# Two-layer transformer with grouped-query attention, neighbourhood attention, RWKV mixing and feed-forward blocks

A Trainium2 kernel in Tile, and a series of changes to it. Each change is traced through the code, then its result is given.

The kernel keeps activations as 128-partition feature tiles with tokens along the free dimension: columns 0 to 255 are a latent grid of 4 rows by 64 columns, and columns 256 to 511 are context. Each call of `gemm` runs on the TensorEngine as three matmuls per k tile over high and low parts of weights and activations, accumulated in PSUM and evacuated by the ScalarEngine and VectorEngine. A mixer computes three branches, `gqa`, `na` and `rwkv`, and `merge` adds them with a gate into `self.M`. The RWKV recurrence in `rwkv_chain` walks 8 chunks of 64 tokens in two directions and collects both directions in the one-bank tile `po`. Pools with tagged slots hold the SBUF and PSUM tiles, and the framework derives the waits between engines and DMAs from the tiles that each instruction reads and writes.

## The inputs

The reference program's inputs, by name, type and shape:

~~~text
x: float32 [1, 256, 1024]
c: float32 [1, 1024]
ctx: float32 [1, 256, 1024]
c_ctx: float32 [1024]
w_ada: float32 [2, 1024, 9216]
b_ada: float32 [2, 9216]
ffn1_wi: float32 [2, 1024, 5632]
ffn1_wo: float32 [2, 2816, 1024]
ffn2_wi: float32 [2, 1024, 5632]
ffn2_wo: float32 [2, 2816, 1024]
ln_g: float32 [2, 3, 1024]
ln_b: float32 [2, 3, 1024]
w_in: float32 [2, 1024, 7296]
att_q_gain: float32 [2, 64]
att_k_gain: float32 [2, 64]
rwkv_mu: float32 [2, 2, 1920]
rwkv_w0: float32 [2, 2, 512]
rwkv_w2: float32 [2, 2, 64, 512]
rwkv_a0: float32 [2, 2, 512]
rwkv_a2: float32 [2, 2, 64, 512]
rwkv_g2: float32 [2, 128, 512]
rwkv_k_k: float32 [2, 512]
rwkv_k_a: float32 [2, 512]
rwkv_r_k: float32 [2, 8, 64]
rwkv_gn_g: float32 [2, 512]
rwkv_gn_b: float32 [2, 512]
na_rpb: float32 [2, 8, 15, 31]
w_branch: float32 [2, 3, 512, 1024]
w_out: float32 [2, 1024, 1024]
~~~

## The kernel

This version passes the check below. Parts that the changes do not touch are left out, as marked.

~~~python
import math
from contextlib import ExitStack
import concourse.bass as bass
import concourse.tile as tile
from concourse import mybir
F32 = mybir.dt.float32
F32R = mybir.dt.float32r
AF = mybir.ActivationFunctionType
ALU = mybir.AluOpType
AX = mybir.AxisListType
PSUM = bass.MemoryType.PSUM
P = 128
D = 1024
KD = 8
SEQ = 256
CTX = 256
NT = SEQ + CTX
FF = 2816
KF = 22
DEPTH = 2
HD = 64
NH = 8
C = 64
NCH = NT // C
GRID_W = 64
NA_KH = 8
NA_KW = 16
ALPHA = (2 * DEPTH) ** 0.25
LN_EPS = 1e-5
RMS_EPS = 1e-6
GN_EPS = 64e-5
KAPPA = -0.5 * math.exp(-0.5)
LAT = slice(0, SEQ)
CTXS = slice(SEQ, NT)
FULL = slice(0, NT)
HALVES = [LAT, CTXS]
NEG = -1.0e30
ORDER = ([4, 5, 6, 7, 0, 1, 2, 3], [7, 6, 5, 4, 3, 2, 1, 0])
T_Q, T_K, T_V, T_R, T_RK, T_RV, T_WD, T_AD, T_GD, T_NQ, T_NK, T_NV, T_G = (
    0, 4, 5, 6, 10, 14, 18, 19, 20, 21, 25, 29, 33)
class Program:
    def __init__(self, tc, A):
        self.tc = tc
        self.nc = tc.nc
        self.A = A
        self.bgq = []
        self.dbg = {}
    def setup(self, ctx):
        tc, nc, A = self.tc, self.nc, self.A
        self.const = ctx.enter_context(tc.tile_pool(name="const", bufs=1))
        self.pers = ctx.enter_context(tc.tile_pool(name="pers", bufs=8))
        self.wp = ctx.enter_context(tc.tile_pool(name="wp", bufs=2))
        self.ps = ctx.enter_context(tc.tile_pool(name="ps", bufs=2, space=PSUM))
        c = self.const
        def cload(name, shape):
            t = c.tile(shape, F32, name="c_" + name)
            nc.sync.dma_start(out=t, in_=A[name])
            return t
        cvec = cload("cvec", [P, KD, 2])
        self.sel = cload("sel", [P, 4])
        self.cs = c.tile([P, KD, 32], F32, name="cs")
        nc.vector.memset(self.cs, 0.0)
        nc.scalar.activation(out=self.cs[:, :, 0:2], in_=cvec, func=AF.Silu)
        self.bada = cload("bada", [P, DEPTH, 9, KD])
        self.lng = cload("lngb", [P, DEPTH, 3, 2, KD])
        self.ident = cload("ident", [P, P])
        self.ones = c.tile([P, P], F32, name="ones")
        nc.vector.memset(self.ones, 1.0 / D)
        self.mhalf = c.tile([P, 8], F32, name="mhalf")
# ... lines 70 to 74 left out
    def mixer_consts(self):
# ... lines 76 to 79 left out
        def cload(name, shape):
            t = c.tile(shape, F32, name="c_" + name)
            nc.sync.dma_start(out=t, in_=A[name])
            return t
# ... lines 84 to 86 left out
        self.lnhalf = c.tile([P, 1], F32, name="lnhalf")
# ... lines 88 to 92 left out
        self.c0 = c.tile([P, DEPTH, 15], F32, name="c0")
        nc.vector.tensor_tensor(out=self.c0, in0=self.mu[:, :, :, 0], in1=self.mu[:, :, :, 1], op=ALU.add)
        nc.vector.tensor_scalar(out=self.c0, in0=self.c0, scalar1=-1.0, scalar2=1.0, op0=ALU.mult, op1=ALU.add)
        self.wah = c.tile([P, DEPTH, 4, 4], F32, name="wah")
        nc.vector.tensor_scalar_mul(self.wah, rp[:, :, 0:4, :], 0.5)
        self.ka2 = c.tile([P, DEPTH, 4], F32, name="ka2")
        nc.vector.tensor_scalar(out=self.ka2, in0=rp[:, :, 5, :], scalar1=-1.0, scalar2=2.0, op0=ALU.mult, op1=ALU.add)
    def ada_pieces(self, l, i):
        nc = self.nc
        st = {}
        def piece(kt):
            if kt == 0:
                st["p"] = self.ps.tile([P, 512], F32, tag="aux", name="ps_ada", bufs=3)
            raw = self.wp.tile([P, 1024], F32, tag="raw", name="raw", bufs=3)
# ... lines 107 to 112 left out
            if kt == KD - 1:
                rows = self.tmp.tile([P, 512], F32, tag="adarow", name="rows", bufs=1)
                nc.vector.tensor_copy(rows, st["p"])
                p2 = self.ps.tile([P, 4, 2, 2], F32, tag="aux", name="ps_ada2", bufs=3)
                for cb in range(4):
                    nc.tensor.matmul(p2[:, cb], rows[:, 128 * cb:128 * cb + 128], self.sel, start=True, stop=True)
                m = self.const.tile([P, KD, 2], F32, name=f"mod{l}_{i}")
# ... lines 120 to 126 left out
    def bg(self, n):
        while n > 0 and self.bgq:
            self.bgq.pop(0)()
            n -= 1
    def bg_all(self):
        self.bg(len(self.bgq))
    def mod_first(self, l):
        g = self.const.tile([P, KD, 2], F32, name="mg_first")
        self.nc.vector.tensor_scalar_add(g, self.mod[l, 1], 1.0)
        return g, self.mod[l, 0]
    def mod_next(self, l, i, ln):
        nc = self.nc
        lg = self.lng[:, ln[0], ln[1], 0, :].unsqueeze(2).to_broadcast([P, KD, 2])
        lb = self.lng[:, ln[0], ln[1], 1, :].unsqueeze(2).to_broadcast([P, KD, 2])
        s1 = self.const.tile([P, KD, 2], F32, name=f"ms{l}_{i}")
        nc.vector.tensor_scalar_add(s1, self.mod[l, i + 1], 1.0)
        g = self.const.tile([P, KD, 2], F32, name=f"mg{l}_{i}")
        b = self.const.tile([P, KD, 2], F32, name=f"mb{l}_{i}")
        nc.vector.tensor_tensor(out=g, in0=s1, in1=lg, op=ALU.mult)
        nc.vector.tensor_tensor(out=b, in0=s1, in1=lb, op=ALU.mult)
        nc.vector.tensor_tensor(out=b, in0=b, in1=self.mod[l, i], op=ALU.add)
        return g, b
    def gate(self, l, i):
        g = self.const.tile([P, KD, 2], F32, name=f"gt{l}_{i}")
        self.nc.vector.tensor_scalar_mul(g, self.mod[l, i], 0.5 / ALPHA)
        return g
    def wload(self, src, n, hp=None, eng="av"):
        nc = self.nc
        raw = self.wp.tile([P, 1024], F32, tag="raw", name="raw", bufs=3)
        if hp is None:
            hi = self.wp.tile([P, 1024], F32R, tag="whi", name="whi")
            lo = self.wp.tile([P, 1024], F32R, tag="wlo", name="wlo")
        else:
            hi = hp.tile([P, 1024], F32R, tag="xwhi", name="whi", bufs=1)
            lo = hp.tile([P, 1024], F32R, tag="xwlo", name="wlo", bufs=1)
# ... lines 162 to 170 left out
    def gemm(self, pt, w, xh, xl, first=True, last=True):
        nc = self.nc
        wh, wl = w
        n = len(xh)
        for k in range(n):
            nc.tensor.matmul(pt, wh[:, k, :], xh[k], start=first and k == 0, stop=False)
            nc.tensor.matmul(pt, wh[:, k, :], xl[k], start=False, stop=False)
            nc.tensor.matmul(pt, wl[:, k, :], xh[k], start=False, stop=last and k == n - 1)
    def split(self, hi, lo, src):
        nc = self.nc
        nc.scalar.activation(out=hi, in_=src, func=AF.Copy)
        nc.vector.tensor_tensor(out=lo, in0=src, in1=hi.bitcast(F32), op=ALU.subtract)
    def new_u(self):
        self.uh = [self.pers.tile([P, NT], F32R, tag="uh", name="uh") for _ in range(KD)]
        self.ul = [self.pers.tile([P, NT], F32R, tag="ul", name="ul") for _ in range(KD)]
    def modulate(self, k, h, src, g, b):
        nc = self.nc
        t = 0 if h.start == 0 else 1
        u = self.tmp.tile([P, SEQ], F32, tag="u", name="u")
        nc.vector.tensor_scalar(out=u, in0=src, scalar1=g[:, k, t:t + 1], scalar2=b[:, k, t:t + 1],
                                op0=ALU.mult, op1=ALU.add)
        self.split(self.uh[k][:, h], self.ul[k][:, h], u)
    def load_x(self, m, full):
        xr = self.tmp.tile([P, NT], F32, tag="xr", name="xr")
        self.nc.sync.dma_start(out=xr[:, full], in_=self.xsrc[m][:, full])
        return xr
    def residual(self, m, pt, xr, h, gate):
        t = 0 if h.start == 0 else 1
        self.nc.vector.scalar_tensor_tensor(out=self.z[m][:, h], in0=pt[:, h], scalar=gate[:, m, t:t + 1],
                                            in1=xr[:, h], op0=ALU.mult, op1=ALU.add)
    def stats_add(self, m, full):
        nc = self.nc
        if m == 1:
            self.zs = self.tmp.tile([P, NT], F32, tag="zs", name="zs", bufs=1)
            nc.gpsimd.tensor_tensor(out=self.zs[:, full], in0=self.z[0][:, full], in1=self.z[1][:, full], op=ALU.add)
        elif 1 < m < KD - 1:
            nc.gpsimd.tensor_tensor(out=self.zs[:, full], in0=self.zs[:, full], in1=self.z[m][:, full], op=ALU.add)
    def rstd(self, sqs, n, cols, scale, eps):
        nc = self.nc
        w = cols.shape[1]
        pt = self.ps.tile([P, 4, 2], F32, tag="aux", name="ps_ss", bufs=3)
# ... lines 212 to 214 left out
        r = self.tmp.tile([P, 4, 2], F32, tag="rs", name="rs")
# ... lines 216 to 219 left out
        bc = self.ps.tile([P, n * P], F32, tag="aux", name="ps_bc", bufs=3)
# ... lines 221 to 226 left out
    def layer_norm(self, l, ln, h, nxt, dst):
        nc, z = self.nc, self.z
        pm = self.ps.tile([P, SEQ], F32, tag="aux", name="ps_mean", bufs=3)
# ... lines 230 to 232 left out
        for k in range(KD):
            nc.vector.tensor_tensor(out=z[k][:, h], in0=z[k][:, h], in1=pm, op=ALU.subtract)
            sq = self.tmp.tile([P, SEQ], F32, tag="sq", name="sq", bufs=3)
            nc.scalar.activation(out=sq, in_=z[k][:, h], func=AF.Square)
            sqs.append(sq)
            if k == 0:
                pt = self.ps.tile([P, 4, 2], F32, tag="aux", name="ps_ss", bufs=3)
# ... lines 240 to 242 left out
        r = self.tmp.tile([P, 2], F32, tag="rs", name="rs")
        nc.vector.tensor_scalar_add(r, pt[:, 0:2, 0], LN_EPS / (ALPHA * ALPHA))
        nc.gpsimd.tensor_tensor(out=r, in0=r, in1=self.mhalf[:, 0:2], op=ALU.pow)
        bc = self.ps.tile([P, SEQ], F32, tag="aux", name="ps_bc", bufs=3)
# ... lines 247 to 249 left out
        for k in range(KD):
# ... lines 251 to 253 left out
            xn = self.tmp.tile([P, SEQ], F32, tag="xn", name="xn")
            nc.gpsimd.tensor_scalar(out=xn, in0=z[k][:, h], scalar1=self.lng[:, l, ln, 0, k:k + 1],
                                    scalar2=self.lng[:, l, ln, 1, k:k + 1], op0=ALU.mult, op1=ALU.add)
            nc.sync.dma_start(out=dst[k][:, h], in_=xn)
    def norm_all(self, l, ln, halves, nxt, final=None):
        if final is None:
            dst = self.tc.dram_tile([KD, P, NT], F32, name=f"xd{l}_{ln}")
        else:
            dst = final
        if nxt is not None:
            self.new_u()
        for h in halves:
            self.layer_norm(l, ln, h, nxt, dst)
        self.xsrc = dst
    def ffn(self, l, which, halves, nxt_fn, nbg, final=None):
# ... lines 269 to 272 left out
        with ExitStack() as ctx:
            self.tmp = ctx.enter_context(self.tc.tile_pool(name=f"ft{l}{which}", bufs=2))
            hp = ctx.enter_context(self.tc.tile_pool(name=f"fh{l}{which}", bufs=KF))
            hh, hl = [], []
            for m in range(KF):
                wg = self.wload(wi[m, 0], 1024)
                wu = self.wload(wi[m, 1], 1024)
                pg = self.ps.tile([P, NT], F32, tag="mm", name="ps_g")
                pu = self.ps.tile([P, NT], F32, tag="mm", name="ps_u")
# ... lines 282 to 286 left out
                sg = self.tmp.tile([P, NT], F32, tag="sg", name="sg")
                nc.scalar.activation(out=sg[:, full], in_=pg[:, full], func=AF.Silu)
                nc.vector.tensor_tensor(out=sg[:, full], in0=pu[:, full], in1=sg[:, full], op=ALU.mult)
                a = hp.tile([P, NT], F32R, tag="hh", name="hh")
                b = hp.tile([P, NT], F32R, tag="hl", name="hl")
# ... lines 292 to 300 left out
            for m in range(KD):
                pt = self.ps.tile([P, NT], F32, tag="mm", name="ps_o")
                self.z[m] = self.pers.tile([P, NT], F32, tag="z", name="z")
                xr = self.load_x(m, full)
                parts = halves if m == KD - 1 else [full]
                def chunk(a, b, e=None):
                    return self.wload(wo[m, :, a:b].rearrange("p k c -> p (k c)"), (b - a) * P, e)
                def use(w, a, b, h):
                    self.gemm(pt[:, h], w, [t[:, h] for t in hh[a:b]], [t[:, h] for t in hl[a:b]], a == 0, b == KF)
# ... lines 310 to 321 left out
    def start(self):
        nc = self.nc
        self.new_u()
        with self.tc.tile_pool(name="t0", bufs=2) as self.tmp:
            self.bgq += self.ada_pieces(0, 0) + self.ada_pieces(0, 1)
            self.bg_all()
            g, b = self.mod_first(0)
            for h in HALVES:
                for k in range(KD):
                    xr = self.tmp.tile([P, SEQ], F32, tag="x0", name="x0", bufs=8)
                    nc.sync.dma_start(out=xr, in_=self.A["xT"][k][:, h])
                    self.modulate(k, h, xr, g, b)
    def proj(self, tile_i, full, split_halves=False, eng="av"):
        w = self.wload(self.A["w_in"][self.l, tile_i], 1024, eng=eng)
        pt = self.ps.tile([P, NT], F32, tag="mm", name="ps_p")
        for h in ([LAT, CTXS] if split_halves and full == FULL else [full]):
            self.gemm(pt[:, h], w, [t[:, h] for t in self.uh], [t[:, h] for t in self.ul])
        return pt
    def transpose4(self, src, dst, n=4):
        nc = self.nc
        pt = self.ps.tile([P, 4, P], F32, tag="aux", name="ps_t", bufs=3)
        for b in range(n):
            nc.tensor.transpose(pt[:, b, :], src[:, P * b:P * b + P], self.ident)
        nc.scalar.activation(out=dst[:, 0:n, :], in_=pt[:, 0:n, :], func=AF.Copy)
    def new_y(self):
        yh = [self.yp.tile([P, NT], F32R, tag="yh", name="yh") for _ in range(4)]
        yl = [self.yp.tile([P, NT], F32R, tag="yl", name="yl") for _ in range(4)]
        return yh, yl
    def attend(self, y, ct, qs, kks, vt, vcol, queries, keys, bias):
# ... lines 351 to 353 left out
        po = self.ps.tile([P, SEQ], F32, tag="aux", name="ps_o", bufs=3)
        for p in range(2):
            rows = slice(HD * p, HD * p + HD)
            pts = self.mp.tile([P, 4, SEQ], F32, tag="pts", name="pts")
            for qb in range(2):
                sp = self.ps.tile([P, NT], F32, tag="aux", name="ps_s", bufs=3)
                nc.tensor.matmul(sp[:, :nk], qs[rows, q0 + P * qb:q0 + P * qb + P], kks[p][rows, keys],
                                 start=True, stop=True)
                mx = self.mp.tile([P, 2], F32, tag="mx", name="mx", bufs=4)
                pr = self.mp.tile([P, NT], F32, tag="pr", name="pr")
                if bias is not None:
                    bt = self.mp.tile([P, SEQ], F32, tag="bias", name="bias")
                    self.bias_tile(bt, 2 * ct + p, qb)
                    sb = self.mp.tile([P, NT], F32, tag="sb", name="sb")
                    nc.vector.scalar_tensor_tensor(out=sb[:, 0:SEQ], in0=sp[:, 0:SEQ], scalar=0.125, in1=bt,
                                                   op0=ALU.mult, op1=ALU.add)
                    nc.scalar.activation(out=sb[:, SEQ:NT], in_=sp[:, SEQ:NT], func=AF.Copy, scale=0.125)
                    src, sc = sb, 1.0
                else:
                    src, sc = sp, 0.125
                nc.vector.tensor_reduce(out=mx[:, 0:1], in_=src[:, :nk], axis=AX.X, op=ALU.max)
                nc.vector.tensor_scalar_mul(mx[:, 0:1], mx[:, 0:1], -sc)
                nc.scalar.activation(out=pr[:, :nk], in_=src[:, :nk], func=AF.Exp, scale=sc, bias=mx[:, 0:1],
                                     accum_out=mx[:, 1:2])
                nc.vector.reciprocal(out=mx[:, 1:2], in_=mx[:, 1:2])
                nc.vector.tensor_scalar_mul(pr[:, :nk], pr[:, :nk], mx[:, 1:2])
                pt = self.ps.tile([P, 4, P], F32, tag="aux", name="ps_t", bufs=3)
                for b in range(nkb):
                    nc.tensor.transpose(pt[:, b, :], pr[:, P * b:P * b + P], self.ident)
                if qb == 0:
                    nc.scalar.activation(out=pts[:, 0:nkb, 0:P], in_=pt[:, 0:nkb, :], func=AF.Copy)
                else:
                    nc.vector.tensor_copy(pts[:, 0:nkb, P:SEQ], pt[:, 0:nkb, :])
            for b in range(nkb):
                nc.tensor.matmul(po[rows, :], vt[:, k0 // P + b, vcol[p]], pts[:, b, :],
                                 start=(b == 0), stop=(b == nkb - 1))
        self.split(y[0][ct][:, queries], y[1][ct][:, queries], po)
    def bias_tile(self, bt, h, qb):
        nc = self.nc
        raw = self.mp.tile([P, SEQ], F32, tag="braw", name="braw")
        nc.sync.dma_start(out=raw, in_=self.A["rpbT"][self.l, h, qb])
        nc.gpsimd.tensor_tensor(out=bt, in0=raw, in1=self.namask[:, qb, :], op=ALU.add)
    def rms(self, pt, full, gain):
        nc = self.nc
        n = (full.stop - full.start) // P
        raw = self.mp.tile([P, NT], F32, tag="sb", name="rms_raw")
        nc.scalar.activation(out=raw[:, full], in_=pt[:, full], func=AF.Copy)
        sq = self.mp.tile([P, NT], F32, tag="pr", name="rms_sq")
        nc.scalar.activation(out=sq[:, full], in_=pt[:, full], func=AF.Square)
        bc = self.rstd([sq], n, self.hsel, 1.0 / HD, RMS_EPS)
        out = self.mp.tile([P, NT], F32, tag="qk", name="qk", bufs=6)
        nc.vector.scalar_tensor_tensor(out=out[:, full], in0=raw[:, full], scalar=gain, in1=bc,
                                       op0=ALU.mult, op1=ALU.mult)
        rot = self.ps.tile([P, SEQ], F32, tag="aux", name="ps_rot", bufs=3)
        nc.tensor.matmul(rot, self.perm, out[:, LAT], start=True, stop=True)
        t = self.mp.tile([P, SEQ], F32, tag="braw", name="rope_t")
        nc.vector.tensor_tensor(out=t, in0=rot, in1=self.sin, op=ALU.mult)
        nc.gpsimd.tensor_tensor(out=out[:, LAT], in0=out[:, LAT], in1=self.cos, op=ALU.mult)
        nc.vector.tensor_tensor(out=out[:, LAT], in0=out[:, LAT], in1=t, op=ALU.add)
        return out
    def gqa(self):
        nc, l = self.nc, self.l
        kn = self.rms(self.proj(T_K, FULL, True), FULL, self.gains[:, l, 1:2])
        ks = self.mp.tile([P, NT], F32, tag="qk", name="qk", bufs=6)
        nc.sync.dma_start(out=ks[0:64, :], in_=kn[64:128, :])
        nc.sync.dma_start(out=ks[64:128, :], in_=kn[0:64, :])
        pv = self.proj(T_V, FULL)
        vs = self.mp.tile([P, NT], F32, tag="sb", name="vs")
        nc.scalar.activation(out=vs, in_=pv, func=AF.Copy)
        vt = self.mp.tile([P, 4, P], F32, tag="vt", name="vt")
        self.transpose4(vs, vt)
        y = self.new_y()
        for ct in range(4):
            q = self.rms(self.proj(T_Q + ct, self.tok), self.tok, self.gains[:, l, 0:1])
            g = ct // 2
            kks = [kn if g == p else ks for p in range(2)]
            vcol = [slice(HD * g, HD * g + HD)] * 2
            self.attend(y, ct, q, kks, vt, vcol, LAT, FULL, None)
            if self.need:
                self.attend(y, ct, q, kks, vt, vcol, CTXS, CTXS, None)
        return y
    def na(self):
        nc = self.nc
        y = self.new_y()
        for ct in range(4):
            tiles = []
            for t0, full in ((T_NQ, self.tok), (T_NK, FULL), (T_NV, FULL)):
                pt = self.proj(t0 + ct, full)
                s = self.mp.tile([P, NT], F32, tag="qk", name="qk", bufs=6)
                nc.scalar.activation(out=s[:, full], in_=pt[:, full], func=AF.Copy)
                tiles.append(s)
            q, k, v = tiles
            vt = self.mp.tile([P, 4, P], F32, tag="vt", name="vt")
            self.transpose4(v, vt)
            vcol = [slice(0, HD), slice(HD, P)]
            self.attend(y, ct, q, [k, k], vt, vcol, LAT, FULL, True)
            if self.need:
                self.attend(y, ct, q, [k, k], vt, vcol, CTXS, CTXS, None)
        return y
    def merge(self, z, y, first, eng):
        nc, tok = self.nc, self.tok
        if first:
            self.M = [self.pers.tile([P, NT], F32, tag="z", name="M") for _ in range(KD)]
        for m in range(KD):
# ... lines 458 to 461 left out
            tg = self.gp.tile([P, NT], F32, tag="tg", name="tg", bufs=1)
            nc.scalar.activation(out=tg[:, tok], in_=pg[:, tok], func=AF.Tanh, scale=0.5)
            pp = self.ps.tile([P, NT], F32, tag="mm", name="ps_b")
            self.gemm(pp[:, tok], w, [t[:, tok] for t in y[0]], [t[:, tok] for t in y[1]])
            if first:
                nc.vector.scalar_tensor_tensor(out=self.M[m][:, tok], in0=tg[:, tok], scalar=1.0, in1=pp[:, tok],
                                               op0=ALU.add, op1=ALU.mult)
            else:
                nc.vector.scalar_tensor_tensor(out=tg[:, tok], in0=tg[:, tok], scalar=1.0, in1=pp[:, tok],
                                               op0=ALU.add, op1=ALU.mult)
                nc.gpsimd.tensor_tensor(out=self.M[m][:, tok], in0=self.M[m][:, tok], in1=tg[:, tok], op=ALU.add)
    def shift(self, i, full):
# ... lines 474 to 478 left out
        out = self.rp.tile([P, NT], F32, tag="sh%d" % (i // 4) if i < 12 else "lora%d" % i, name="sh", bufs=1)
# ... lines 480 to 487 left out
    def t(self):
        return self.rp.tile([P, NT], F32, tag="t", name="t", bufs=7)
    def rwkv(self):
        nc, l, tok, need = self.nc, self.l, self.tok, self.need
        self.shn = 0
        self.shp = [self.rp.tile([P, 2, SEQ + 2], F32, name=f"shp{i}", bufs=1) for i in range(2)]
# ... lines 494 to 496 left out
        for n, shape in (("scan0", [P, NT]), ("marr", [P, 2, P]), ("mlev", [P, 2, 2, C]), ("mblk", [P, 4]),
                         ("eye16", [P, 16, 16])):
            t = self.rp.tile(shape, F32, name="c_" + n, bufs=1)
# ... lines 500 to 514 left out
    def rwkv_prep(self, ct):
        nc, l, tok, need = self.nc, self.l, self.tok, self.need
        pr = self.rwp[:, l]
        lora = self.rp.tile([P, 3, P], F32, tag="lora", name="lora")
# ... lines 519 to 525 left out
        kk = self.rp.tile([P, NT], F32, tag="kk", name="kk", bufs=1)
        nc.vector.scalar_tensor_tensor(out=kk, in0=k, scalar=pr[:, 4, ct:ct + 1], in1=bc, op0=ALU.mult, op1=ALU.mult)
        st = dict(r=r, k=k, v=v, lora=lora)
        X = self.rp.tile([P, NCH, 2, 2, C], F32, tag="X", name="X", bufs=1)
        pv = self.ps.tile([P, NCH, C], F32, tag="aux", name="ps_v", bufs=3)
# ... lines 531 to 541 left out
        return st
    def place(self, pt, src, j, p, half):
        rows = slice(HD * p, HD * p + HD)
        self.nc.tensor.matmul(pt[C * half:C * half + C, j, :], src[rows, C * j:C * j + C], self.ident[rows, rows],
                              start=True, stop=True)
    def rwkv_dir(self, ct, z, r, k, kk, lora):
# ... lines 548 to 550 left out
        def ch(a):
            return a.rearrange("p (j t) -> p j t", t=C)
        pw = self.ps.tile([P, NT], F32, tag="aux", name="ps_w", bufs=3)
# ... lines 554 to 556 left out
        pa = self.ps.tile([P, NT], F32, tag="aux", name="ps_a", bufs=3)
# ... lines 558 to 561 left out
        S = self.t()
        nc.vector.tensor_tensor_scan(S, self.scan0, sw, 0.0, ALU.mult, ALU.add)
        if z == 0:
            Q = S
            X = sw
            nc.vector.tensor_tensor(out=X, in0=S, in1=sw, op=ALU.subtract)
            last = C - 1
        else:
            X = S
            nc.vector.tensor_tensor(out=ch(X), in0=ch(S)[:, :, C - 1:C].to_broadcast([P, NCH, C]), in1=ch(S),
                                    op=ALU.subtract)
            Q = sw
# ... lines 574 to 579 left out
        pc = self.rp.tile([P, NCH], F32, tag="pc", name="pc", bufs=4)
        nc.vector.tensor_copy(pc, ch(Q)[:, :, last])
        ar = self.rp.tile([P, NCH, 2, C], F32, tag="ar", name="ar", bufs=2)
# ... lines 583 to 593 left out
        G = self.gram(z, bt, kt, ar)
# ... lines 595 to 598 left out
        for p in range(2):
            pt = self.ps.tile([P, NCH, C], F32, tag="aux", name="ps_kb", bufs=3)
# ... lines 601 to 603 left out
            t = self.rp.tile([P, NCH, C], F32, tag="kb", name="kb", bufs=4)
# ... lines 605 to 607 left out
    def gram(self, z, bt, kt, ar):
        nc = self.nc
        nr = NCH if self.need else NCH // 2
        G = [self.rp.tile([P, NCH, P], F32, tag="G", name="G", bufs=4) for _ in range(2)]
        m = self.marr[:, z, :].unsqueeze(1)
        for jh in range(2):
            pts = [self.ps.tile([P, 4, P], F32, tag="aux", name=f"ps_g{p}", bufs=3) for p in range(2)]
# ... lines 615 to 627 left out
    def inverse(self, dirs):
        nc, tc = self.nc, self.tc
        halves = [slice(0, HD), slice(HD, P)]
        def ch(a):
            return a.rearrange("p (j t) -> p j t", t=C)
        dn = tc.dram_tile([NCH, 2, P, 16], F32, name="dn")
        dr = tc.dram_tile([2, NCH, 2, P, 16], F32, name="dr")
        for z in range(2):
            G = dirs[z]["G"]
# ... lines 637 to 647 left out
            ec = self.rp.tile([P, NCH, 16], F32, tag="ec", name="ec", bufs=2)
            nc.vector.tensor_reduce(out=ec, in_=e.rearrange("p (j b t) -> p j t b", j=NCH, b=4), axis=AX.X, op=ALU.add)
            nc.sync.dma_start(out=dn[:, z].rearrange("j g t -> g j t"), in_=ec)
        N = self.rp.tile([P, 16, 16], F32, tag="N", name="N", bufs=1)
        nc.sync.dma_start(out=N, in_=dn.rearrange("j z (g s) t -> (j z g) (s t)", s=16))
        R = self.rp.tile([P, 16, 16], F32, tag="R", name="R", bufs=1)
        tm = self.rp.tile([P, 64], F32, tag="tm", name="tm", bufs=1)
# ... lines 655 to 664 left out
        for z in range(2):
            d = dirs[z]
            G = d["G"]
            full = []
            for tag, i, bufs in (("W", z, 2), ("T", 1 - z, 1)):
                c = self.rp.tile([P, NCH, 16], F32, tag="ec", name="cc", bufs=2)
                nc.sync.dma_start(out=c, in_=dr[i, :, z].rearrange("j g t -> g j t"))
                t = self.rp.tile([P, NCH, C], F32, tag=tag, name=tag, bufs=bufs) if tag == "W" else ch(self.t())
# ... lines 673 to 677 left out
            W, T = full
            for lev in range(2):
# ... lines 680 to 685 left out
                def mm(name, a, b):
                    pt = self.ps.tile([P, NCH, C], F32, tag="aux", name=name, bufs=3)
                    for j in range(NCH):
                        for h in halves:
                            nc.tensor.matmul(pt[h, j, :], a[h, j, :], b[h, j, :], start=True, stop=True)
                    return pt
                px = mm("ps_x", lt, T)
                X = ch(self.t())
# ... lines 694 to 700 left out
            for p in range(2):
                h = halves[p]
                nc.gpsimd.tensor_scalar(out=G[p][h, :, 0:C], in0=d["ar"][h, :, 0, :], scalar1=1.0, scalar2=None,
                                        op0=ALU.mult)
    def rwkv_chain(self, ct, st):
        nc, need = self.nc, self.need
        halves = [slice(0, HD), slice(HD, P)]
        X, dirs = st["X"], st["z"]
        po = self.ps.tile([P, NCH, C], F32, tag="po", name="ps_oo", bufs=1)
        units = [(z, p) for z in range(2) for p in range(2)]
        seen = set()
        for s in range(NCH):
            js = [ORDER[z][s] for z in range(2)]
            first = s == 0
            out = [z for z in range(2) if need or js[z] < 4]
            zp = self.ps.tile([P, 2, C], F32, tag="ch", name="ps_z", bufs=2)
            for z, p in units:
                rows = halves[1 - p] if first else slice(0, P)
                nc.tensor.matmul(zp[halves[p], z, :], dirs[z]["G"][p][rows, js[z], 0:C], X[rows, s, z, p, :],
                                 start=True, stop=True)
            zs = self.rp.tile([P, 2, C], F32, tag="zs", name="zs")
            nc.scalar.activation(out=zs, in_=zp, func=AF.Copy)
            if not first:
                for z in out:
                    for p in range(2):
                        h, j = halves[p], js[z]
                        nc.tensor.matmul(po[h, j, :], X[h, s, z, p, :], dirs[z]["ar"][h, j, 1, :],
                                         start=p not in seen, stop=False)
                        seen.add(p)
                if s < NCH - 1:
                    hq = self.rp.tile([P, 2, C], F32, tag="hq", name="hq")
                    for z, p in units:
                        nc.gpsimd.tensor_scalar(out=hq[halves[p], z, :], in0=X[halves[p], s, z, p, :],
                                                scalar1=dirs[z]["pc"][halves[p], js[z]:js[z] + 1], scalar2=None,
                                                op0=ALU.mult)
            up = self.ps.tile([P, 2, C], F32, tag="ch", name="ps_u", bufs=2)
            for z, p in units:
                h = halves[p]
                nc.tensor.matmul(up[h, z, :], dirs[z]["W"][h, js[z], :], zs[h, z, :], start=True, stop=True)
            nc.scalar.activation(out=X[halves[0], s, :, 0, :], in_=up[halves[0]], func=AF.Copy)
            nc.vector.tensor_copy(X[halves[1], s, :, 1, :], up[halves[1]])
            if s < NCH - 1:
                hp = self.ps.tile([P, 2, C], F32, tag="ch", name="ps_h", bufs=2)
                for z, p in units:
                    nc.tensor.matmul(hp[halves[p], z, :], dirs[z]["kb"][p][:, js[z], :], X[:, s, z, p, :],
                                     start=True, stop=True)
                for p in range(2):
                    h = halves[p]
                    if first:
                        nc.vector.tensor_copy(X[h, s + 1, :, p, :], hp[h])
                    else:
                        nc.vector.tensor_tensor(out=X[h, s + 1, :, p, :], in0=hp[h], in1=hq[h], op=ALU.add)
            for z in out:
                for p in range(2):
                    j = js[z]
                    new = p not in seen
                    seen.add(p)
                    nc.tensor.matmul(po[halves[p], j, :], X[:, s, z, p, :], dirs[z]["G"][p][:, j, C:P],
                                     start=new, stop=(s == NCH - 1 and z == 1))
        return po
    def rwkv_out(self, ct, st, po, y):
# ... lines 762 to 766 left out
        pm = self.ps.tile([P, NT], F32, tag="aux", name="ps_gm", bufs=3)
# ... lines 768 to 778 left out
        pb = self.ps.tile([P, NT], F32, tag="aux", name="ps_bo", bufs=3)
        nc.tensor.matmul(pb[:, tok], self.hdiag, rk[:, tok], start=True, stop=True)
        nc.vector.tensor_tensor(out=rk[:, tok], in0=pb[:, tok], in1=st["v"][:, tok], op=ALU.mult)
        nc.vector.scalar_tensor_tensor(out=os_[:, tok], in0=os_[:, tok], scalar=pr[:, 8, ct:ct + 1], in1=rk[:, tok],
                                       op0=ALU.add, op1=ALU.add)
        pg = self.ps.tile([P, NT], F32, tag="aux", name="ps_gg", bufs=3)
        nc.tensor.matmul(pg[:, tok], st["lora"][:, 2, :], self.gdt[:, tok], start=True, stop=True)
        nc.vector.tensor_tensor(out=os_[:, tok], in0=os_[:, tok], in1=pg[:, tok], op=ALU.mult)
        self.split(y[0][ct][:, tok], y[1][ct][:, tok], os_[:, tok])
    def dump(self, name, y):
        if name in self.dbg:
            o = self.dbg[name]
            for ct in range(4):
                for h in range(2):
                    self.nc.sync.dma_start(out=o[h, ct][:, self.tok], in_=y[h][ct][:, self.tok].bitcast(F32))
    def mixer(self, l, need, nxt_fn):
        nc, tc = self.nc, self.tc
        self.l, self.need = l, need
        self.tok = tok = FULL if need else LAT
        halves = HALVES if need else [LAT]
        self.mixer_consts()
        with ExitStack() as ctx:
            self.yp = ctx.enter_context(tc.tile_pool(name=f"y{l}", bufs=8))
            self.gp = ctx.enter_context(tc.tile_pool(name=f"g{l}", bufs=2))
            self.tmp = self.gp
            with tc.tile_pool(name=f"m1{l}", bufs=2) as self.mp:
                for n, shape in (("cos", [P, SEQ]), ("sin", [P, SEQ]), ("namask", [P, 2, SEQ])):
                    t = self.mp.tile(shape, F32, name="c_" + n, bufs=1)
                    nc.sync.dma_start(out=t, in_=self.A[n])
                    setattr(self, n, t)
                ya = self.gqa()
# ... lines 810 to 813 left out
            with tc.tile_pool(name=f"m2{l}", bufs=2) as self.rp:
                self.weng = "pp"
                yr = self.rwkv()
                self.dump("yr", yr)
                self.merge(2, yn, False, "pp")
            self.merge(1, yr, False, "av")
        with tc.tile_pool(name=f"m3{l}", bufs=2) as self.tmp:
            mh = [self.pers.tile([P, NT], F32R, tag="uh", name="mh") for _ in range(KD)]
            ml = [self.pers.tile([P, NT], F32R, tag="ul", name="ml") for _ in range(KD)]
            for m in range(KD):
                self.split(mh[m][:, tok], ml[m][:, tok], self.M[m][:, tok])
            gate = self.gate(l, 5)
            nxt = nxt_fn()
            self.z = [None] * KD
            for m in range(KD):
                w = self.wload(self.A["w_out"][l, m], 1024)
                pt = self.ps.tile([P, NT], F32, tag="mm", name="ps_wo")
                self.z[m] = self.pers.tile([P, NT], F32, tag="z", name="z")
                xr = self.load_x(m, tok)
                for h in (halves if m == KD - 1 else [tok]):
                    self.gemm(pt[:, h], w, [t[:, h] for t in mh], [t[:, h] for t in ml])
                for h in halves:
# ... lines 836 to 838 left out
    def whole(self, out):
        self.start()
        for l in range(DEPTH):
# ... lines 842 to 850 left out
            else:
                self.ffn(l, "ffn2", [LAT], lambda: None, 0, final=out)
def pack(I):
    import numpy as np
    f = np.float32
    A = {}
    xt = np.concatenate([I["x"][0], I["ctx"][0]], 0)
    A["xT"] = xt.T.reshape(KD, P, NT)
    A["cvec"] = np.stack([I["c"][0], I["c_ctx"]], 1).reshape(KD, P, 2).transpose(1, 0, 2)
    A["w_ada"] = I["w_ada"].reshape(DEPTH, KD, P, 9, 1024).transpose(0, 3, 1, 2, 4)
    A["bada"] = I["b_ada"].reshape(DEPTH, 9, KD, P).transpose(3, 0, 1, 2)
    A["lngb"] = np.stack([I["ln_g"], I["ln_b"]], 2).reshape(DEPTH, 3, 2, KD, P).transpose(4, 0, 1, 2, 3)
    for n in ("ffn1", "ffn2"):
        A[n + "_wi"] = I[n + "_wi"].reshape(DEPTH, KD, P, 2, KF, P).transpose(0, 4, 3, 2, 1, 5).reshape(
            DEPTH, KF, 2, P, KD * P)
        A[n + "_wo"] = I[n + "_wo"].reshape(DEPTH, KF, P, KD, P).transpose(0, 3, 2, 1, 4)
    A["w_in"] = I["w_in"].reshape(DEPTH, KD, P, 57, P).transpose(0, 3, 2, 1, 4).reshape(DEPTH, 57, P, KD * P)
    A["w_branch"] = I["w_branch"].reshape(DEPTH, 3, 4, P, 4, 2, P).transpose(0, 1, 4, 3, 5, 2, 6).reshape(
        DEPTH, 3, 4, P, 1024)
    A["w_out"] = I["w_out"].reshape(DEPTH, KD, P, KD, P).transpose(0, 3, 2, 1, 4).reshape(DEPTH, KD, P, KD * P)
    A["lora"] = np.stack([I["rwkv_w2"].reshape(DEPTH, P, 512), I["rwkv_a2"].reshape(DEPTH, P, 512), I["rwkv_g2"]],
                         2).reshape(DEPTH, P, 3, 4, P).transpose(0, 3, 1, 2, 4)
    A["gains"] = np.stack([np.concatenate([I["att_q_gain"]] * 2, 1), np.concatenate([I["att_k_gain"]] * 2, 1)],
                          2).transpose(1, 0, 2)
    rows = [I["rwkv_w0"][:, 0], I["rwkv_w0"][:, 1], I["rwkv_a0"][:, 0], I["rwkv_a0"][:, 1], I["rwkv_k_k"],
            I["rwkv_k_a"], I["rwkv_r_k"].reshape(DEPTH, 512), I["rwkv_gn_g"], I["rwkv_gn_b"]]
    A["rwp"] = np.stack(rows, 1).reshape(DEPTH, 9, 4, P).transpose(3, 0, 1, 2)
    A["mu"] = I["rwkv_mu"].reshape(DEPTH, 2, 15, P).transpose(3, 0, 2, 1)
    r = np.arange(SEQ) // GRID_W
    c = np.arange(SEQ) % GRID_W
    dr = r[None, :] - r[:, None] + NA_KH - 1
    dc = np.clip(c[None, :] - c[:, None] + NA_KW - 1, 0, 2 * NA_KW - 2)
    A["rpbT"] = I["na_rpb"][:, :, dr, dc].reshape(DEPTH, NH, 2, P, SEQ)
    sel = np.zeros((P, 4), f)
    for g in range(4):
        for w in range(2):
            sel[32 * g + w, (g % 2) * 2 + w] = 1
    A["sel"] = sel
    A["ident"] = np.eye(P, dtype=f)
    A["hsel"] = np.repeat(np.eye(2, dtype=f), HD, 0)
    A["hdiag"] = np.kron(np.eye(2, dtype=f), np.ones((HD, HD), f))
    half = HD // 2
    inv = (10000.0 ** (-np.arange(0, half, 2, dtype=f) / half)).astype(f)
    ang = np.stack([r.astype(f)[:, None] * inv, c.astype(f)[:, None] * inv], 1)
    cs = np.zeros((2, HD, SEQ), f)
    pm = np.zeros((HD, HD), f)
    for ax in range(2):
        for hf in range(2):
            for i in range(16):
                o = ax * 32 + hf * 16 + i
                cs[0, o] = np.cos(ang[:, ax, i])
                cs[1, o] = np.sin(ang[:, ax, i])
                pm[ax * 32 + (1 - hf) * 16 + i, o] = 1.0 if hf else -1.0
    A["cos"], A["sin"] = np.tile(cs[0], (2, 1)), np.tile(cs[1], (2, 1))
    A["perm"] = np.kron(np.eye(2, dtype=f), pm)
    c0 = np.clip(c - NA_KW // 2, 0, GRID_W - NA_KW)
    ok = (c[None, :] >= c0[:, None]) & (c[None, :] < c0[:, None] + NA_KW)
    A["namask"] = np.where(ok, 0.0, NEG).astype(f).reshape(2, P, SEQ).transpose(1, 0, 2)
    s0 = np.ones((P, NT), f)
    s0[:, ::C] = 0
    A["scan0"] = s0
    i = np.arange(C)
    lt = (i[:, None] < i[None, :]).astype(f)
    le = (i[:, None] <= i[None, :]).astype(f)
    marr = np.stack([np.concatenate([lt, le], 1), np.concatenate([lt.T, le.T], 1)], 1)
    A["marr"] = np.concatenate([marr, marr], 0)
    mlev = np.zeros((C, 2, 2, C), f)
    for lev in range(2):
        b = 16 << lev
        same = (i[:, None] // (2 * b)) == (i[None, :] // (2 * b))
        up = same & ((i[:, None] // b) % 2 == 0) & ((i[None, :] // b) % 2 == 1)
        mlev[:, 0, lev] = up
        mlev[:, 1, lev] = up.T
    A["mlev"] = np.concatenate([mlev, mlev], 0)
    A["mblk"] = np.tile(np.repeat(np.eye(4, dtype=f), 16, 0), (2, 1))
    A["eye16"] = np.tile(np.eye(16, dtype=f)[None], (P, 1, 1))
    return {k: np.ascontiguousarray(v, dtype=f) for k, v in A.items()}
def kernel(**inputs):
    import numpy as np
    import concourse.bacc as bacc
    from concourse.bass_utils import run_bass_kernel_spmd
    arrays = pack({k: np.asarray(v) for k, v in inputs.items()})
    nc = bacc.Bacc("TRN2", target_bir_lowering=False, num_devices=1)
    aps = {k: nc.dram_tensor("in_" + k, v.shape, F32, kind="ExternalInput").ap() for k, v in arrays.items()}
    out = nc.dram_tensor("out_y", (KD, P, SEQ), F32, kind="ExternalOutput").ap()
# ... lines 936 to 943 left out
~~~

## The check

Each version is built for the chip and then run in the instruction-level simulator with its race detector on. The run must end, and the outputs must be finite and agree with the reference within bounds. A version can fail by a data race (a PSUM bank conflict among them), a semaphore race, a deadlock, NaN or inf, wrong values, a read of memory that it has not written, or a refusal by the build. The simulator fills memory that was never written with NaN and refuses most reads of bytes that still belong to an earlier tile. Tile gives a tile its slot at its first write; tiles of one tag take their slots in the order in which the code first writes them, while other ready work may be reordered; a deadlock over slots is found when the kernel is built.

## Change 1, to the kernel above

~~~diff
--- before.py
+++ after.py
@@ -35,6 +35,7 @@
 FULL = slice(0, NT)
 HALVES = [LAT, CTXS]
 NEG = -1.0e30
+RPB_W = 2 * GRID_W - 1
 ORDER = ([4, 5, 6, 7, 0, 1, 2, 3], [7, 6, 5, 4, 3, 2, 1, 0])
 T_Q, T_K, T_V, T_R, T_RK, T_RV, T_WD, T_AD, T_GD, T_NQ, T_NK, T_NV, T_G = (
     0, 4, 5, 6, 10, 14, 18, 19, 20, 21, 25, 29, 33)
@@ -387,12 +388,22 @@
             for b in range(nkb):
                 nc.tensor.matmul(po[rows, :], vt[:, k0 // P + b, vcol[p]], pts[:, b, :],
                                  start=(b == 0), stop=(b == nkb - 1))
-        self.split(y[0][ct][:, queries], y[1][ct][:, queries], po)
+        if bias is None:
+            self.split(y[0][ct][:, queries], y[1][ct][:, queries], po)
+        else:
+            def g(a):
+                return a.rearrange("p (r c) -> p r c", c=GRID_W)
+            self.split(g(y[0][ct][:, queries]), g(y[1][ct][:, queries]), g(po)[:, :, ::-1])
     def bias_tile(self, bt, h, qb):
         nc = self.nc
         raw = self.mp.tile([P, SEQ], F32, tag="braw", name="braw")
-        nc.sync.dma_start(out=raw, in_=self.A["rpbT"][self.l, h, qb])
-        nc.gpsimd.tensor_tensor(out=bt, in0=raw, in1=self.namask[:, qb, :], op=ALU.add)
+        src = self.A["rpb"][self.l, h]
+        for r in range(2):
+            ap = bass.AP(tensor=src.tensor, offset=src.offset + (NA_KH - 1 - 2 * qb - r) * RPB_W,
+                         ap=[[1, GRID_W], [RPB_W, SEQ // GRID_W], [1, GRID_W]])
+            nc.sync.dma_start(out=raw[GRID_W * r:GRID_W * r + GRID_W, :].rearrange("p (r c) -> p r c", c=GRID_W),
+                              in_=ap)
+        nc.gpsimd.tensor_tensor(out=bt, in0=raw, in1=self.namask, op=ALU.add)
     def rms(self, pt, full, gain):
         nc = self.nc
         n = (full.stop - full.start) // P
@@ -440,7 +451,14 @@
             for t0, full in ((T_NQ, self.tok), (T_NK, FULL), (T_NV, FULL)):
                 pt = self.proj(t0 + ct, full)
                 s = self.mp.tile([P, NT], F32, tag="qk", name="qk", bufs=6)
-                nc.scalar.activation(out=s[:, full], in_=pt[:, full], func=AF.Copy)
+                if t0 == T_NQ:
+                    nc.scalar.activation(out=s[:, LAT].rearrange("p (r c) -> p r c", c=GRID_W),
+                                         in_=pt[:, LAT].rearrange("p (r c) -> p r c", c=GRID_W)[:, :, ::-1],
+                                         func=AF.Copy)
+                    if self.need:
+                        nc.scalar.activation(out=s[:, CTXS], in_=pt[:, CTXS], func=AF.Copy)
+                else:
+                    nc.scalar.activation(out=s[:, full], in_=pt[:, full], func=AF.Copy)
                 tiles.append(s)
             q, k, v = tiles
             vt = self.mp.tile([P, 4, P], F32, tag="vt", name="vt")
@@ -802,7 +820,7 @@
             self.gp = ctx.enter_context(tc.tile_pool(name=f"g{l}", bufs=2))
             self.tmp = self.gp
             with tc.tile_pool(name=f"m1{l}", bufs=2) as self.mp:
-                for n, shape in (("cos", [P, SEQ]), ("sin", [P, SEQ]), ("namask", [P, 2, SEQ])):
+                for n, shape in (("cos", [P, SEQ]), ("sin", [P, SEQ]), ("namask", [P, SEQ])):
                     t = self.mp.tile(shape, F32, name="c_" + n, bufs=1)
                     nc.sync.dma_start(out=t, in_=self.A[n])
                     setattr(self, n, t)
@@ -876,11 +894,8 @@
             I["rwkv_k_a"], I["rwkv_r_k"].reshape(DEPTH, 512), I["rwkv_gn_g"], I["rwkv_gn_b"]]
     A["rwp"] = np.stack(rows, 1).reshape(DEPTH, 9, 4, P).transpose(3, 0, 1, 2)
     A["mu"] = I["rwkv_mu"].reshape(DEPTH, 2, 15, P).transpose(3, 0, 2, 1)
-    r = np.arange(SEQ) // GRID_W
-    c = np.arange(SEQ) % GRID_W
-    dr = r[None, :] - r[:, None] + NA_KH - 1
-    dc = np.clip(c[None, :] - c[:, None] + NA_KW - 1, 0, 2 * NA_KW - 2)
-    A["rpbT"] = I["na_rpb"][:, :, dr, dc].reshape(DEPTH, NH, 2, P, SEQ)
+    w = GRID_W - NA_KW
+    A["rpb"] = np.pad(I["na_rpb"], ((0, 0), (0, 0), (0, 0), (w, w)))
     sel = np.zeros((P, 4), f)
     for g in range(4):
         for w in range(2):
@@ -889,6 +904,8 @@
     A["ident"] = np.eye(P, dtype=f)
     A["hsel"] = np.repeat(np.eye(2, dtype=f), HD, 0)
     A["hdiag"] = np.kron(np.eye(2, dtype=f), np.ones((HD, HD), f))
+    r = np.arange(SEQ) // GRID_W
+    c = np.arange(SEQ) % GRID_W
     half = HD // 2
     inv = (10000.0 ** (-np.arange(0, half, 2, dtype=f) / half)).astype(f)
     ang = np.stack([r.astype(f)[:, None] * inv, c.astype(f)[:, None] * inv], 1)
@@ -905,7 +922,8 @@
     A["perm"] = np.kron(np.eye(2, dtype=f), pm)
     c0 = np.clip(c - NA_KW // 2, 0, GRID_W - NA_KW)
     ok = (c[None, :] >= c0[:, None]) & (c[None, :] < c0[:, None] + NA_KW)
-    A["namask"] = np.where(ok, 0.0, NEG).astype(f).reshape(2, P, SEQ).transpose(1, 0, 2)
+    ok = ok.reshape(SEQ // GRID_W, GRID_W, SEQ)[:, ::-1]
+    A["namask"] = np.where(ok, 0.0, NEG).astype(f).reshape(2, P, SEQ)[0]
     s0 = np.ones((P, NT), f)
     s0[:, ::C] = 0
     A["scan0"] = s0
~~~

The change replaces the expanded `rpbT` with a padded `rpb` read through overlapping windows, reverses latent query columns within each grid row, keeps one `namask` block, and un-reverses `po` in `split`. Two things are to be checked: whether the `bass.AP` in `bias_tile` gives each reversed query its own bias row, and whether `g(po)[:, :, ::-1]` returns the columns of `y` to token order.

`pack` pads 31 column offsets by `w` = 64 − 16 = 48 on each side, giving 127 = `RPB_W`. For partition a of query row 2qb + r, key row k and key column c, the descriptor reads padded row 7 − 2qb − r + k, between 4 and 10 of 15, and padded column a + c, at most 126. Query column x needs column c − x + 63, so x = 63 − a. The DMA page of the Trainium skill lets a source name elements repeatedly.

`na` puts token column 63 − a at column a of `s`, and `[:, ::-1]` reverses the query axis of `ok` alike. `ok` compares columns only, so block 0 serves both `qb`. Padding zeros lie beyond offset 15, where `NEG` masks them. Each query meets its own bias row.

`po` takes its columns from `pts` in the order of `s`. `g(po)[:, :, ::-1]` gives column c of `y` the `po` column 63 − c, which holds token c. `split` uses one view for `hi` and `lo`, and context calls pass `None` with unreversed queries.

Verdict: it passes the check.

Result: the version passed the check.

## Change 2, to the kernel above

~~~diff
--- before.py
+++ after.py
@@ -387,7 +387,12 @@
             for b in range(nkb):
                 nc.tensor.matmul(po[rows, :], vt[:, k0 // P + b, vcol[p]], pts[:, b, :],
                                  start=(b == 0), stop=(b == nkb - 1))
-        self.split(y[0][ct][:, queries], y[1][ct][:, queries], po)
+        if bias is None:
+            self.split(y[0][ct][:, queries], y[1][ct][:, queries], po)
+        else:
+            def g(a):
+                return a.rearrange("p (r c) -> p r c", c=GRID_W)
+            self.split(g(y[0][ct][:, queries]), g(y[1][ct][:, queries]), g(po)[:, :, ::-1])
     def bias_tile(self, bt, h, qb):
         nc = self.nc
         raw = self.mp.tile([P, SEQ], F32, tag="braw", name="braw")
~~~

The change makes `attend`, when `bias` is given, pass `split` grid-row views of `y` and a view of `po` whose columns run backwards within each grid row. Two things are to be checked: whether the query columns of `po` lie in reversed order within each grid row, and whether `hi`, `lo` and `src` in `split` name the same elements in one order.

`na` fills the query tile by `nc.scalar.activation(out=s[:, full], in_=pt[:, full], func=AF.Copy)`, a straight copy. Each block of 128 query columns becomes the rows of `sp`, and the transposes carry those rows in order into columns `0:P` and `P:SEQ` of `pts`. `po` takes its columns from `pts[:, b, :]`. The rows of `rpbT` are in token order as well. Column 64r + c of `po` therefore holds token 64r + c, with nothing reversed.

In `split`, `hi` is written from `src`, and `lo` is `src` minus `hi`, all three indexed by the same (p, r, c). High and low parts agree with each other. The element that `src` names at (r, c), however, is column 64r + 63 − c of `po`.

Column 0 of `y` thus receives token 63, and column 64 receives token 127. Since c = 63 − c has no whole solution, all 256 latent columns receive another token's attention. `merge` multiplies `[t[:, tok] for t in y[0]]` by weights and by the gate `tg` column for column, so the wrong token gets each result.

Verdict: it gives wrong values.

Result: the version gave wrong values.

~~~text
output 0 (1, 256, 1024): relative error 4.498e-02 (under 2e-2 is asked for); farthest at (0, 22, 95): 3.4275705814361572 for 3.9022247791290283
~~~

## Change 3, to the kernel above

~~~diff
--- before.py
+++ after.py
@@ -723,10 +723,11 @@
             if not first:
                 for z in out:
                     for p in range(2):
+                        if p not in seen:
+                            continue
                         h, j = halves[p], js[z]
                         nc.tensor.matmul(po[h, j, :], X[h, s, z, p, :], dirs[z]["ar"][h, j, 1, :],
-                                         start=p not in seen, stop=False)
-                        seen.add(p)
+                                         start=False, stop=False)
                 if s < NCH - 1:
                     hq = self.rp.tile([P, 2, C], F32, tag="hq", name="hq")
                     for z, p in units:
~~~

The change makes `rwkv_chain` skip the matmul of `X` with `ar` into `po` for a half not yet in `seen`, and issue the others with `start=False`. Two things are to be checked: whether every output chunk past the first step receives its `ar` term in `po` when `need` is false, and whether the first matmul into each half of `po` carries `start=True`.

With `need` false, `out` keeps only directions whose `js[z]` is below 4. `ORDER` gives chunks 4 to 7 in steps 0 to 3 for both directions, so `out` is empty there and `seen` stays empty. Step 4 has chunk 0 for z = 0 and chunk 3 for z = 1. The first loop of that step meets `if p not in seen` for all four (z, p) pairs, and each one continues, because `seen.add(p)` now stands only in the later loop. The product of `X` with `dirs[z]["ar"][h, j, 1, :]` is never issued for these two pairs of direction and chunk.

The later loop of step 4 then gives `start=True` at z = 0 to each half. `po` is 8 × 64 fp32, one 2 KiB bank; by the Trainium skill's PSUM page that clears the bits of the whole bank on those quadrants, so chunk 3 is overwritten properly. The start flag holds.

The skipped product carries the state that `X[h, s + 1, :, p, :]` received from four context chunks. By the later loop `up` has replaced it in `X`. Latent chunks 0 and 3 lose that contribution in one direction each.

Verdict: it gives wrong values.

Result: the version gave wrong values.

~~~text
output 0 (1, 256, 1024): relative error 3.125e-01 (under 2e-2 is asked for); farthest at (0, 255, 265): -1.1863065958023071 for -6.9123640060424805
~~~
